# A change to a kernel

A Trainium2 kernel in Tile. Each change is traced through the code before it is run; then its result is given, and at the end why.

## The inputs

From the reference program:

~~~python
D_MODEL = 1024
BATCH = 1
SEQ = 512
DEPTH = 2
MLA_HEADS = 8
MLA_NOPE = 64
MLA_ROPE = 32
MLA_V = 64
MLA_Q_RANK = 768
MLA_KV_RANK = 256
DSA_HEADS = 4
DSA_DIM = 64
IDX_HEADS = 8
IDX_DIM = 32
DSA_TOPK_MAX = 256
RET_HEADS = 4
RET_DK = 64
RET_DV = 64
RET_CHUNK = 128
D_FF = 4 * D_MODEL
ROPE_THETA = 10000.0
EPS = 1e-6
Q_BLOCK = 128
MIX_WIDTH = MLA_HEADS * MLA_V + DSA_HEADS * DSA_DIM + RET_HEADS * RET_DV
MLA_COLS = (MLA_Q_RANK, MLA_KV_RANK, MLA_ROPE)
DSA_COLS = (DSA_HEADS * DSA_DIM, DSA_DIM, DSA_DIM, IDX_HEADS * IDX_DIM, IDX_DIM, IDX_HEADS)
RET_COLS = (RET_HEADS * RET_DK, RET_HEADS * RET_DK, RET_HEADS * RET_DV, RET_HEADS * RET_DV)
SPLITS = MLA_COLS + DSA_COLS + RET_COLS
IN_WIDTH = sum(SPLITS)
kernel_name = 'hymba_mla_dsa_retention_block'
_drawn_inputs = setup_inputs
def setup_inputs(seed: int = 0) -> dict:
    key = jax.random.key(seed)
    ks = jax.random.split(key, 16)
    def nrm(k, shape, scale):
        return jax.random.normal(k, shape, jnp.float32) * scale
    def gain(k, shape):
        return 1.0 + 0.05 * jax.random.normal(k, shape, jnp.float32)
    return {
        'x': nrm(ks[0], (BATCH, SEQ, D_MODEL), 1.0),
        'g_mix': gain(ks[1], (DEPTH, D_MODEL)),
        'w_in': nrm(ks[2], (DEPTH, D_MODEL, IN_WIDTH), D_MODEL ** -0.5),
        'g_q': gain(ks[3], (DEPTH, MLA_Q_RANK)),
        'w_uq': nrm(ks[4], (DEPTH, MLA_Q_RANK, MLA_HEADS * (MLA_NOPE + MLA_ROPE)), MLA_Q_RANK ** -0.5),
        'g_kv': gain(ks[5], (DEPTH, MLA_KV_RANK)),
        'w_ukv': nrm(ks[6], (DEPTH, MLA_KV_RANK, MLA_HEADS * (MLA_NOPE + MLA_V)), MLA_KV_RANK ** -0.5),
        'g_ret': gain(ks[7], (DEPTH, RET_HEADS * RET_DV)),
        'w_out': nrm(ks[8], (DEPTH, MIX_WIDTH, D_MODEL), MIX_WIDTH ** -0.5),
        'g_mlp': gain(ks[9], (DEPTH, D_MODEL)),
        'w_ff1': nrm(ks[10], (DEPTH, D_MODEL, D_FF), D_MODEL ** -0.5),
        'w_ff2': nrm(ks[11], (DEPTH, D_FF, D_MODEL), D_FF ** -0.5),
        'g_final': gain(ks[12], (D_MODEL,)),
    }
def setup_inputs(seed=0):
    import zlib
    import numpy as np
    out = dict(_drawn_inputs(seed))
    spreads = {}
    factors = {'g_q': 8.0, 'g_kv': 3.972, 'g_ret': 2.814}
    for name, (base, spread) in spreads.items():
        noise = np.random.default_rng([zlib.crc32(name.encode()), seed]).standard_normal(out[name].shape)
        drawn = base * np.exp(spread * noise) if base else spread * noise
        out[name] = __import__('jax').numpy.asarray(drawn.astype(out[name].dtype))
    for name, factor in factors.items():
        out[name] = (out[name] * factor).astype(out[name].dtype)
    return out
~~~

## The kernel

This version passes the check below.

~~~python
from collections import deque
import numpy as np
import concourse.bass as bass
import concourse.tile as tile
from concourse import mybir
from concourse._compat import with_exitstack
F32 = mybir.dt.float32
FR = mybir.dt.float32r
BF = mybir.dt.bfloat16
AF = mybir.ActivationFunctionType
ALU = mybir.AluOpType
AX = mybir.AxisListType
P = 128
T = 512
NB = 4
DEPTH = 2
KD = 8
EPS = 1e-6
LAG = 4
TOPN = 6
PEB = 3
GB = 17
PB = 6
HP_W = 100
HP_E = 60
LP_T = 200
FT = 1
WB = 4
TOPK = 128
NEG = -1e30
GONE = -3e38
IDX_SCALE = (8 ** -0.5) * (32 ** -0.5)
A_SCALE = 96 ** -0.5
B_SCALE = 64 ** -0.5
G_MIX, G_MLP, G_Q, G_KV, G_RET, G_LAYER = 0, 8, 16, 22, 24, 26
G_FIN = DEPTH * G_LAYER
T_C64, T_S64, T_C32, T_S32, T_CM, T_SM, T_RQ, T_RK = 0, 1, 2, 3, 4, 5, 6, 10
@with_exitstack
def trunk_kernel(ctx, tc, xT, gains, win, wtk, wuq, wukv, wout, wff1, wff2, tabs, cf, cb, outT):
    nc = tc.nc
    PS = bass.MemoryType.PSUM
    one = ctx.enter_context(tc.tile_pool(name="one", bufs=1))
    sb = ctx.enter_context(tc.tile_pool(name="sb", bufs=1))
    pp = ctx.enter_context(tc.tile_pool(name="pp", bufs=1, space=PS))
    dp = ctx.enter_context(tc.tile_pool(name="dp", bufs=1, space=bass.MemoryType.DRAM))
    xd = [dp.tile([P, T], F32, name=f"xd{k}") for k in range(KD)]
    count = {"n": 0, "w": 0}
    def nm(s):
        count["n"] += 1
        return f"{s}_{count['n']}"
    def S(tag, bufs, shape=None, dt=F32):
        return sb.tile(shape or [P, T], dt, tag=tag, bufs=bufs, name=nm(tag))
    def g_(dt=F32, shape=None):
        return S("g", GB, shape, dt)
    def x_():
        return S("x", 8)
    def u_(dt=FR):
        return S("u", 16, None, dt)
    def qk_():
        return S("qk", 8, [P, 2, T], FR)
    def p_():
        return S("p", PB, [P, 2, T], FR)
    def v_(shape):
        return S("v", 4, shape, FR)
    def tiny(w, tag="tiny", bufs=8, dt=F32):
        return sb.tile([P, w], dt, tag=tag, bufs=bufs, name=nm(tag))
    def mm_ps():
        return pp.tile([P, T], F32, tag="mm", bufs=3, name=nm("mm"))
    def sc_ps():
        return pp.tile([P, T], F32, tag="sc", bufs=3, name=nm("sc"))
    def o_ps():
        return pp.tile([P, T], F32, tag="o", bufs=2, name=nm("o"))
    def R(ap):
        return ap.bitcast(F32)
    def mm(out, lhsT, rhs, start, stop):
        nc.tensor.matmul(out, lhsT, rhs, start=start, stop=stop)
    def mm3(out, ah, al, bh, bl, start, stop):
        mm(out, ah, bh, start, False)
        mm(out, ah, bl, False, False)
        mm(out, al, bh, False, stop)
    nc.scalar.preload_act_table_set("natural_log_exp_and_others")
    gn = one.tile([P, G_FIN + 8], F32, name="gn")
    nc.sync.dma_start(gn, gains)
    x = [x_() for k in range(KD)]
    for k in range(KD):
        nc.sync.dma_start(x[k], xT[k])
    cft = one.tile([P, 640], F32, name="cft")
    nc.sync.dma_start(cft, cf)
    ident, cmq, m01, blk = cft[:, 0:128], cft[:, 128:256], cft[:, 256:512], cft[:, 512:640]
    cbt = one.tile([P, 1024], BF, name="cbt")
    nc.sync.dma_start(cbt, cb)
    id4, cq256, ck256 = cbt[:, 0:512], cbt[:, 512:768], cbt[:, 768:1024]
    idb = cbt[:, 0:128]
    ones = one.tile([P, 1], F32, name="ones")
    nc.gpsimd.memset(ones, 1.0)
    epst = one.tile([P, 1], F32, name="epst")
    nc.gpsimd.memset(epst, EPS)
    def gcol(i):
        return gn[:, i : i + 1]
    mode = {"hi": "a", "lo": "v"}
    def copy_fr(out, src, eng):
        if eng == "a":
            nc.scalar.activation(out, src, AF.Copy)
        elif eng == "p":
            nc.gpsimd.tensor_scalar(out, src, 1.0, 1.0, op0=ALU.mult, op1=ALU.mult)
        else:
            nc.vector.tensor_copy(out, src)
    def wchunk(src, width, parts=2):
        with tc.high_priority(HP_W):
            return wchunk_(src, width, parts)
    def wchunk_(src, width, parts):
        raw = S("wr", 2, [P, 1024])[:, :width]
        nc.sync.dma_start(raw, src)
        res = []
        w = width // parts
        for c in range(parts):
            hi, lo = S("wh", WB, None, FR)[:, :w], S("wl", WB, None, FR)[:, :w]
            rc = raw[:, c * w : (c + 1) * w]
            n = count["w"]
            count["w"] += 1
            copy_fr(hi, rc, mode["hi"][n % len(mode["hi"])])
            if mode["lo"][n % len(mode["lo"])] == "v":
                nc.vector.tensor_sub(lo, rc, R(hi))
            else:
                nc.gpsimd.tensor_sub(lo, rc, R(hi))
            res.append((hi, lo))
        return res
    def gemm(wsrc, kk, acts):
        kk = list(kk)
        parts = 2 if len(kk) > 2 else 1
        ch = wchunk(wsrc, len(kk) * P, parts)
        out = mm_ps()
        per = len(kk) // parts
        for j, k in enumerate(kk):
            ah, al = acts[k]
            h, l = ch[j // per]
            js = slice(j % per * P, j % per * P + P)
            mm3(out, h[:, js], l[:, js], ah, al, j == 0, j == len(kk) - 1)
        return out
    def split(src, hi, lo, eng="a"):
        copy_fr(hi, src, eng)
        nc.vector.tensor_sub(lo, src, R(hi))
    def rsqrt4(v, w):
        l = tiny(w)
        nc.scalar.activation(l, v, AF.Ln)
        y = tiny(w)
        nc.scalar.activation(y, l, AF.Exp, scale=-0.5)
        a = tiny(w)
        nc.vector.tensor_mul(a, y, y)
        nc.vector.tensor_mul(a, a, v)
        nc.vector.tensor_scalar(a, a, -0.5, 1.5, op0=ALU.mult, op1=ALU.add)
        nc.vector.tensor_mul(y, y, a)
        return y
    def stats(ss, dim, r2=None):
        ps = sc_ps()
        for b in range(NB):
            mm(ps[:, b : b + 1], ss[:, b * P : (b + 1) * P], ones, True, True)
        v = tiny(4)
        if r2 is None:
            nc.vector.tensor_scalar(v, ps[:, :4], 1.0 / dim, EPS, op0=ALU.mult, op1=ALU.add)
        else:
            nc.vector.scalar_tensor_tensor(v, ps[:, :4], 1.0 / dim, r2, op0=ALU.mult, op1=ALU.mult)
            nc.vector.tensor_scalar(v, v, EPS, None, op0=ALU.add)
        return rsqrt4(v, 4)
    def bcast(y, out):
        ps = sc_ps()
        for b in range(NB):
            nc.tensor.transpose(ps[:, b * P : (b + 1) * P], y[:, b : b + 1].to_broadcast([P, P]), ident)
        nc.scalar.activation(out, ps, AF.Copy)
    def sumsq_add(ss, src, first):
        if first:
            nc.scalar.activation(ss, src, AF.Square)
        else:
            s = g_()
            nc.scalar.activation(s, src, AF.Square)
            nc.gpsimd.tensor_add(ss, ss, s)
    def make_u(xk, gc):
        uh, ul = u_(), u_()
        nc.scalar.activation(uh, xk, AF.Copy, scale=gc)
        nc.vector.scalar_tensor_tensor(ul, xk, gc, R(uh), op0=ALU.mult, op1=ALU.subtract)
        return uh, ul
    def table(i):
        t = g_()
        nc.sync.dma_start(t, tabs[i])
        return t
    def rope(z, ct, st, swaps):
        zs = g_()
        for dst, src in swaps:
            nc.sync.dma_start(zs[dst], z[src])
        nc.gpsimd.tensor_mul(z, z, ct)
        nc.gpsimd.tensor_mul(zs, zs, st)
        nc.vector.tensor_add(z, z, zs)
        return z
    half = [(slice(0, 64), slice(64, 128)), (slice(64, 128), slice(0, 64))]
    odd = [(slice(0, P, 2), slice(1, P, 2)), (slice(1, P, 2), slice(0, P, 2))]
    mixed = []
    for r0, w in ((0, 32), (64, 16), (96, 16)):
        mixed.append((slice(r0, r0 + w), slice(r0 + w, r0 + 2 * w)))
        mixed.append((slice(r0 + w, r0 + 2 * w), slice(r0, r0 + w)))
    k8 = list(range(8))
    ss = S("ss", 1)
    for k in range(KD):
        if k == 0:
            nc.scalar.activation(ss, x[0], AF.Square)
        else:
            s = g_()
            nc.scalar.activation(s, x[k], AF.Square)
            nc.vector.tensor_add(ss, ss, s)
    pend = deque()
    pvs = {}
    def push(f):
        pend.append(f)
        while len(pend) > LAG:
            pend.popleft()()
    def flush():
        while pend:
            pend.popleft()()
    def pv_step(i, ph, pl, vh, vl, done):
        q0 = P * min(i, 2)
        if i == 0:
            pvs["o"], pvs["l"], pvs["h"] = o_ps(), vl, ph
        o = pvs["o"]
        mm(o[:, q0:], vh, ph, i == 0, False)
        mm(o[:, q0:], vh, pl, False, False)
        if i > 0:
            mm(o[:, q0:], vl, ph, False, False)
        if i == NB - 1:
            mm(o, pvs["l"], pvs["h"], False, True)
            done(o)
    def recip(y, s):
        nc.scalar.activation(y, s, AF.Ln)
        nc.scalar.activation(y, y, AF.Exp, scale=-1.0)
        nc.gpsimd.tensor_mul(s, s, y)
    xsrc = xT
    for l in range(DEPTH):
        G0 = l * G_LAYER
        mode.update(hi="a", lo="vvp")
        u = [make_u(x[k], gcol(G0 + G_MIX + k)) for k in range(KD)]
        rtok = tiny(4, "rtok", 2)
        y = stats(ss, 1024)
        nc.vector.tensor_copy(rtok, y)
        rb = g_()
        bcast(rtok, rb)
        def win_tile(n):
            return gemm(win[l, n], k8, u)
        def scaled(ps):
            z = g_()
            with tc.high_priority(HP_E):
                nc.vector.tensor_mul(z, ps, rb)
            return z
        z = scaled(win_tile(0))
        z = rope(z, table(T_CM), table(T_SM), mixed)
        kmh, kml = S("km", 2, None, FR), S("km", 2, None, FR)
        split(z, kmh, kml)
        kst = g_(FR, [96, T])
        nc.sync.dma_start(R(kst[0:32]), R(kmh[96:128]))
        nc.sync.dma_start(R(kst[32:64]), R(kmh[96:128]))
        nc.sync.dma_start(R(kst[64:96]), R(kml[96:128]))
        nc.gpsimd.memset(R(kmh[96:97]), -1.0)
        ct, st = table(T_C32), table(T_S32)
        qst = []
        for t in range(2):
            z = rope(scaled(win_tile(1 + t)), ct, st, half)
            qh, ql = g_(FR), g_(FR)
            split(z, qh, ql)
            s = v_([96, 4, 384])
            nc.sync.dma_start(R(s[0:32]), R(qh[:, P:]))
            nc.sync.dma_start(R(s[32:64]), R(ql[:, P:]))
            nc.sync.dma_start(R(s[64:96]), R(qh[:, P:]))
            qst.append(s)
        vth, vtl = v_([P, NB, 384]), v_([P, NB, 384])
        nc.gpsimd.memset(R(vth[:, :, 0:64]), 1.0)
        nc.gpsimd.memset(R(vtl[:, :, 0:64]), 0.0)
        wtok = tiny(32, "wtok", 1)
        tps = [mm_ps(), mm_ps(), o_ps(), o_ps()]
        for c in range(3):
            nk = min(3, KD - 3 * c)
            for j, (h_, l_) in enumerate(wchunk(wtk[l, c][:, : nk * 328], nk * 328, nk)):
                k = 3 * c + j
                ah, al = u[k]
                for b in range(NB):
                    bs = slice(b * P, (b + 1) * P)
                    mm3(tps[b][:, :328], ah[:, bs], al[:, bs], h_, l_, k == 0, k == KD - 1)
        for b in range(NB):
            o = tps[b]
            z = g_()
            with tc.high_priority(HP_E):
                nc.scalar.activation(z[:, :328], o[:, :328], AF.Copy, scale=rtok[:, b : b + 1])
            nc.vector.tensor_scalar(wtok[:, b * 8 : b * 8 + 8], z[:, 320:328], IDX_SCALE, None, op0=ALU.mult)
            mu = tiny(4)
            zv = z[:, 64:320].rearrange("p (h d) -> p h d", h=4)
            nc.vector.tensor_reduce(mu, zv, axis=AX.X, op=ALU.add)
            nc.vector.tensor_scalar(mu, mu, 1.0 / 64, None, op0=ALU.mult)
            nc.vector.tensor_sub(zv, zv, mu.rearrange("p (h o) -> p h o", o=1).to_broadcast([P, 4, 64]))
            split(z[:, :320], vth[:, b, 64:384], vtl[:, b, 64:384])
        mix = [(None, None)] * 8
        fill_top, fill_ret = deque(), deque()
        maskadd = [cq256, None, None, None]
        accs = [None]
        for j in range(1, NB):
            n = P * (j + 1)
            acc = g_()[:, :n]
            for h in range(8):
                ps = sc_ps()[:, :n]
                mm(ps, qst[h // 4][:, h % 4, (j - 1) * P : j * P], kst[:, :n], True, True)
                r = g_()[:, :n]
                nc.scalar.activation(r, ps, AF.Relu)
                wcol = wtok[:, j * 8 + h : j * 8 + h + 1]
                if h == 0:
                    nc.vector.tensor_scalar(acc, r, wcol, None, op0=ALU.mult)
                else:
                    nc.vector.scalar_tensor_tensor(acc, r, wcol, acc, op0=ALU.mult, op1=ALU.add)
            nc.vector.tensor_add(acc[:, j * P :], acc[:, j * P :], cmq)
            accs.append(acc)
        def top_round(j):
            with tc.high_priority(-LP_T):
                m8 = tiny(8, "m8", 6)
                nc.vector.max(m8, accs[j])
                nc.vector.match_replace(out=accs[j], in_to_replace=m8, in_values=accs[j], imm_value=GONE)
        def top_mask(j):
            ma = S(f"ma{j}", 1, [P, P * (j + 1)], BF)
            nc.vector.tensor_scalar(ma, accs[j], -2e38, NEG, op0=ALU.is_gt, op1=ALU.mult)
            maskadd[j] = ma
        for _ in range(TOPK // 8):
            for j in range(1, NB):
                fill_top.append((top_round, j))
        for j in range(1, NB):
            fill_top.append((top_mask, j))
        def filler(n_top, n_ret):
            for q, n in ((fill_top, n_top), (fill_ret, n_ret)):
                for _ in range(n):
                    if q:
                        f, *a = q.popleft()
                        f(*a)
        rqk = []
        sgs = [None, None]
        rts = [None, None]
        def rq_tile(pr, base, tb):
            z = rope(scaled(win_tile(base + pr)), table(tb + 2 * pr), table(tb + 2 * pr + 1), odd)
            a = qk_()
            split(z, a[:, 0], a[:, 1])
            rqk.append(a)
        def ret_score(pr, e, i):
            rq, rk = rqk[2 * pr], rqk[2 * pr + 1]
            rows = slice(64 * e, 64 * e + 64)
            q0 = P * min(i, 2)
            n = T - q0
            ps = sc_ps()[:, :n]
            ks = slice(i * P, (i + 1) * P)
            mm3(ps, rk[rows, 0, ks], rk[rows, 1, ks], rq[rows, 0, q0:], rq[rows, 1, q0:], True, True)
            pt = p_()[:, :, :n]
            ph, pl = pt[:, 0], pt[:, 1]
            split(ps, ph, pl)
            w = P if i < 3 else 2 * P
            mb = m01[:, 2 * P - w :].rearrange("p (o n) -> p o n", o=1).to_broadcast([P, 2, w])
            nc.gpsimd.tensor_mul(pt[:, :, :w], R(pt[:, :, :w]), mb)
            cs = slice(128 + P * pr, 256 + P * pr)
            push(lambda: pv_step(i, ph, pl, vth[:, i, cs], vtl[:, i, cs], lambda o: ret_done(pr, e, o)))
        def ret_done(pr, e, o):
            rows = slice(64 * e, 64 * e + 64)
            if e == 0:
                rts[pr] = g_()
            rt = rts[pr]
            nc.scalar.activation(rt[rows], o[rows], AF.Copy)
            if e == 0:
                return
            sg = sgs[pr]
            sq = g_()
            nc.scalar.activation(sq, rt, AF.Square)
            ps = sc_ps()
            mm(ps, blk, sq, True, True)
            yv = g_()
            nc.scalar.activation(yv, ps, AF.Ln, bias=epst)
            nc.scalar.activation(yv, yv, AF.Exp, scale=-0.5)
            nc.gpsimd.tensor_mul(sq, yv, yv)
            nc.vector.scalar_tensor_tensor(sq, ps, EPS, sq, op0=ALU.add, op1=ALU.mult)
            nc.gpsimd.tensor_scalar(sq, sq, -0.5, 1.5, op0=ALU.mult, op1=ALU.add)
            nc.gpsimd.tensor_mul(yv, yv, sq)
            nc.vector.scalar_tensor_tensor(rt, rt, gcol(G0 + G_RET + pr), yv, op0=ALU.mult, op1=ALU.mult)
            nc.gpsimd.tensor_mul(rt, rt, sg)
            mh, ml = g_(FR), g_(FR)
            split(rt, mh, ml)
            mix[6 + pr] = (mh, ml)
        dq = []
        def aq_tile(t):
            a = (qk_(), qk_())
            dq.append(a)
            nc.gpsimd.memset(R(a[0][64:96]), 0.0)
            z = rope(scaled(win_tile(9 + t)), table(T_C64), table(T_S64), half)
            qh, ql = g_(FR), g_(FR)
            split(z, qh, ql)
            nc.sync.dma_start(R(a[0][0:64]), R(qh))
            nc.sync.dma_start(R(a[1][0:64]), R(ql))
        def rg_tile(pr):
            sg = scaled(win_tile(7 + pr))
            e = g_()
            nc.vector.tensor_scalar(e, sg, -80.0, -1.0, op0=ALU.max, op1=ALU.mult)
            nc.scalar.activation(e, e, AF.Exp)
            nc.gpsimd.tensor_scalar(e, e, 1.0, 1.0, op0=ALU.mult, op1=ALU.add)
            nc.vector.reciprocal(e, e)
            nc.gpsimd.tensor_mul(sg, sg, e)
            sgs[pr] = sg
        class LowRank:
            def __init__(self, n0, cnt, gc, dim):
                self.n0, self.cnt, self.gc, self.dim = n0, cnt, gc, dim
                self.raws = []
                self.s2 = None
            def tile(self, t):
                if t == 0:
                    self.s2 = S("ss", 1)
                ps = win_tile(self.n0 + t)
                z = x_()
                nc.scalar.activation(z, ps, AF.Copy)
                sumsq_add(self.s2, z, t == 0)
                self.raws.append(z)
            def factor(self):
                r2 = tiny(4)
                nc.vector.tensor_mul(r2, rtok, rtok)
                y = stats(self.s2, self.dim, r2)
                f = tiny(4)
                nc.vector.tensor_mul(f, y, rtok)
                self.fb = g_()
                bcast(f, self.fb)
            def convert(self):
                res = []
                for t in range(self.cnt):
                    z = self.raws[t]
                    nc.vector.scalar_tensor_tensor(z, z, gcol(self.gc + t), self.fb, op0=ALU.mult, op1=ALU.mult)
                    h_, l_ = u_(), u_()
                    split(z, h_, l_, "a")
                    res.append((h_, l_))
                return res
        rq_tile(0, 3, T_RQ)
        filler(FT, 0)
        rq_tile(0, 5, T_RK)
        filler(FT, 0)
        for e in range(2):
            for i in range(NB):
                fill_ret.append((ret_score, 0, e, i))
        rq_tile(1, 3, T_RQ)
        filler(FT, 1)
        rq_tile(1, 5, T_RK)
        filler(FT, 1)
        for e in range(2):
            for i in range(NB):
                fill_ret.append((ret_score, 1, e, i))
        for t in range(2):
            rg_tile(t)
            filler(FT, 1)
        for t in range(2):
            aq_tile(t)
            filler(FT, 1)
        kv = LowRank(11, 2, G0 + G_KV, 256)
        for t in range(2):
            kv.tile(t)
            filler(FT, 1)
        kv.factor()
        cq = LowRank(13, 6, G0 + G_Q, 768)
        for t in range(6):
            cq.tile(t)
            filler(FT, 1)
        filler(0, 16)
        flush()
        cq.factor()
        kvn = kv.convert()
        uq = cq.convert()
        aug = [96, 32]
        rrow = [slice(64, 96), slice(0, 32)]
        krows = [slice(0, 97), slice(0, 128)]
        prow = [slice(0, 96), slice(0, 128)]
        mk = [(qk_(), qk_()) for _ in range(2)]
        mq = {}
        for e in range(2):
            if e:
                nc.gpsimd.memset(R(mk[e][0][32:64]), 0.0)
                nc.gpsimd.memset(R(mk[e][1][32:64]), 0.0)
            nc.gpsimd.memset(R(mk[e][0][aug[e] : aug[e] + 1]), -1.0)
            for i, km in enumerate((kmh, kml)):
                for pr in range(2):
                    nc.sync.dma_start(R(mk[e][i][rrow[e], pr]), R(km[64:96]))
        vv = []
        wk = []
        def round_head(rd):
            vh, vl = v_([P, NB, 2, 192]), v_([P, NB, 2, 192])
            for pr in range(2):
                nc.gpsimd.memset(R(vh[:, :, pr, 64:128]), 1.0)
                nc.gpsimd.memset(R(vl[:, :, pr, 64:128]), 0.0)
            vv.append((vh, vl))
            z = g_()
            ps = gemm(wuq[l, 4 + rd], range(6), uq)
            nc.scalar.activation(z, ps, AF.Copy)
            z = rope(z, table(T_C32), table(T_S32), half)
            rh, rl = g_(FR), g_(FR)
            split(z, rh, rl)
            wk.append((rh, rl))
            ((wkh, wkl),) = wchunk(wukv[l, rd][:, 512:], 512, 1)
            for b in range(NB):
                ps = mm_ps()[:, :256]
                for k in range(2):
                    ah, al = kvn[k]
                    vs = slice(k * 256, 256 + k * 256)
                    mm3(ps, ah[:, b * P : (b + 1) * P], al[:, b * P : (b + 1) * P], wkh[:, vs], wkl[:, vs],
                        k == 0, k == 1)
                dsth = vh[:, b].rearrange("p r (e d) -> p r e d", e=3)[:, :, 0:3:2]
                dstl = vl[:, b].rearrange("p r (e d) -> p r e d", e=3)[:, :, 0:3:2]
                src = ps.rearrange("p (r e d) -> p r e d", r=2, e=2)
                nc.scalar.activation(dsth, src, AF.Copy)
                nc.vector.tensor_sub(dstl, src, R(dsth))
        def pair_q(gp):
            rd, pr = divmod(gp, 2)
            psq = gemm(wuq[l, gp], range(6), uq)
            psk = gemm(wukv[l, rd][:, pr * 256 : pr * 256 + 256], range(2), kvn)
            for e in range(2):
                mq[gp, e] = q = (S("x", 8, None, FR), S("x", 8, None, FR))
                for i in range(2):
                    if e:
                        nc.gpsimd.memset(R(q[i][32:64]), 0.0)
                    nc.sync.dma_start(R(q[i][rrow[e]]), R(wk[rd][i][2 * pr + e : 128 : 4]))
            mtp = tiny(8)
            for e in range(2):
                rows = slice(64 * e, 64 * e + 64)
                q = mq[gp, e]
                split(psq[rows], q[0][rows], q[1][rows])
                split(psk[rows], mk[e][0][rows, pr], mk[e][1][rows, pr])
                kr = prow[e]
                ps = sc_ps()
                for j in range(2):
                    o = ps[:, 256 * j : 256 * j + 256]
                    mm(o, q[0][kr, j * P : (j + 1) * P], mk[e][0][kr, pr, :256], True, False)
                    if j == 0:
                        mm(o, idb, cq256, False, True)
                    else:
                        mm(o[:, P:], idb, cq256[:, :P], False, True)
                nc.vector.tensor_reduce(mtp[:, 4 * e : 4 * e + 2],
                                        ps.rearrange("p (j k) -> p j k", j=2), axis=AX.X, op=ALU.max)
                for j in (2, 3):
                    n = P * (j + 1)
                    ps = sc_ps()[:, :n]
                    mm(ps, q[0][kr, j * P : (j + 1) * P], mk[e][0][kr, pr, :n], True, False)
                    mm(ps[:, j * P :], idb, cq256[:, :P], False, True)
                    nc.vector.tensor_reduce(mtp[:, 4 * e + j : 4 * e + j + 1], ps, axis=AX.X, op=ALU.max)
            ps = sc_ps()
            nc.tensor.transpose(ps[0:8, 0:P], mtp, ident)
            mr = sb.tile([16, P], FR, tag="mr", bufs=2, name=nm("mr"))
            nc.scalar.activation(mr[0:8], ps[0:8, 0:P], AF.Copy)
            for e in range(2):
                nc.sync.dma_start(R(mq[gp, e][0][aug[e] : aug[e] + 1]), R(mr[4 * e : 4 * e + 4]))
        oss = {}
        def pair_done(gp, e, o):
            s = oss[gp] if e else g_()
            oss[gp] = s
            nc.scalar.activation(s[64 * e : 64 * e + 64], o[64 - 64 * e : 128 - 64 * e], AF.Copy)
            oss[gp, e] = o
            if e == 0:
                return
            y = g_()
            recip(y, s)
            for e in range(2):
                rows = slice(64 * e, 64 * e + 64)
                nc.vector.tensor_mul(y[rows], oss[gp, e][rows], y[rows])
            nc.vector.scalar_tensor_tensor(s, s, 2.0, y, op0=ALU.subtract, op1=ALU.mult)
            mt_ = qk_()
            mh, ml = mt_[:, 0], mt_[:, 1]
            nc.scalar.activation(mh, s, AF.Copy, scale=-1.0)
            nc.vector.scalar_tensor_tensor(ml, s, -1.0, R(mh), op0=ALU.mult, op1=ALU.subtract)
            mix[gp] = (mh, ml)
        def pair_attn(gp):
            rd, pr = divmod(gp, 2)
            vh, vl = vv[rd]
            for e in range(2):
                qh, ql = mq[gp, e]
                kh, kl = mk[e][0][:, pr], mk[e][1][:, pr]
                kr, k1 = krows[e], prow[e]
                cs = slice(64 * e, 64 * e + 128)
                for i in range(NB):
                    q0 = P * min(i, 2)
                    n = T - q0
                    ks = slice(i * P, (i + 1) * P)
                    ps = sc_ps()[:, :n]
                    mm(ps, kh[kr, ks], qh[kr, q0:], True, False)
                    mm(ps, kh[k1, ks], ql[k1, q0:], False, False)
                    if i < 3:
                        mm(ps[:, :P], idb, ck256[:, P:], False, False)
                    else:
                        mm(ps, idb, ck256, False, False)
                    mm(ps, kl[k1, ks], qh[k1, q0:], False, True)
                    pe = S("pe", PEB)[:, :n]
                    nc.scalar.activation(pe, ps, AF.Exp, scale=A_SCALE)
                    pt = p_()[:, :, :n]
                    ph, pl = pt[:, 0], pt[:, 1]
                    split(pe, ph, pl, "p")
                    push(lambda i=i, ph=ph, pl=pl, e=e, cs=cs: pv_step(
                        i, ph, pl, vh[:, i, pr, cs], vl[:, i, pr, cs], lambda o: pair_done(gp, e, o)))
        def dsa_max():
            mt = tiny(16, "mt", 2)
            mtv = mt.rearrange("p (h j) -> p j h", j=NB)
            for j in range(NB):
                n = max(2, j + 1) * P
                per = T // n
                for h0 in range(0, 4, per):
                    ps = sc_ps()
                    for h in range(h0, h0 + per):
                        o = ps[:, (h - h0) * n : (h - h0 + 1) * n]
                        mm(o, dq[h // 2][0][0:64, h % 2, j * P : (j + 1) * P], kmh[0:64, :n], True, False)
                        mm(o, idb, maskadd[j][:, :n], False, True)
                    nc.vector.tensor_reduce(mtv[:, j, h0 : h0 + per],
                                            ps[:, : per * n].rearrange("p (h k) -> p h k", h=per),
                                            axis=AX.X, op=ALU.max)
            ps = sc_ps()
            nc.tensor.transpose(ps[0:16, 0:P], mt, ident)
            mr = sb.tile([16, P], FR, tag="mr", bufs=2, name=nm("mr"))
            nc.scalar.activation(mr, ps[0:16, 0:P], AF.Copy)
            for t in range(2):
                nc.sync.dma_start(R(dq[t][0][96:97]), R(mr[8 * t : 8 * t + 8]))
        def dsa_all():
            for t in (4, 5):
                mix[t] = (g_(FR), g_(FR))
            dsa_o = [None]
            def dsa_pv(j, i, ph, pl):
                if i == 0:
                    dsa_o[0] = o_ps()
                o = dsa_o[0]
                mm3(o, vth[:, i, 0:128], vtl[:, i, 0:128], ph, pl, i == 0, i == j)
                if i < j:
                    return
                js = slice(j * P, (j + 1) * P)
                hs = slice(64, 128)
                s, y, oh = g_(), g_(), g_()
                nc.scalar.activation(s[hs], o[0:64], AF.Copy)
                recip(y[hs], s[hs])
                nc.vector.tensor_mul(y[hs], o[hs], y[hs])
                nc.vector.scalar_tensor_tensor(s[hs], s[hs], 2.0, y[hs], op0=ALU.subtract, op1=ALU.mult)
                oh = oh.bitcast(FR)
                nc.scalar.activation(oh[hs], s[hs], AF.Copy, scale=-1.0)
                s4 = s[hs].rearrange("p (t e n) -> p t e n", t=2, e=2)
                h4 = oh[hs].rearrange("p (t e n) -> p t e n", t=2, e=2)
                for h in range(4):
                    rows = slice(64 * (h % 2), 64 * (h % 2) + 64)
                    nc.scalar.activation(mix[4 + h // 2][0][rows, js], s4[:, h // 2, h % 2], AF.Copy, scale=-1.0)
                    nc.vector.scalar_tensor_tensor(mix[4 + h // 2][1][rows, js], s4[:, h // 2, h % 2], -1.0,
                                                   R(h4[:, h // 2, h % 2]), op0=ALU.mult, op1=ALU.subtract)
            def dsa_score(j, i):
                js = slice(j * P, (j + 1) * P)
                ps = sc_ps()
                ks = slice(i * P, (i + 1) * P)
                for t in range(2):
                    pt = ps[:, t * 256 : t * 256 + 256]
                    mm(pt, kmh[0:97, ks], dq[t][0][0:97, :, js], True, False)
                    mm(pt, kmh[0:64, ks], dq[t][1][0:64, :, js], False, False)
                    mm(pt, maskadd[j][:, ks], id4[:, :256], False, False)
                    mm(pt, kml[0:64, ks], dq[t][0][0:64, :, js], False, True)
                pe = S("pe", PEB)
                nc.scalar.activation(pe, ps, AF.Exp, scale=B_SCALE)
                pp_ = p_()
                ph, pl = pp_[:, 0], pp_[:, 1]
                split(pe, ph, pl, "p")
                push(lambda: dsa_pv(j, i, ph, pl))
            for j in range(NB):
                for i in range(j + 1):
                    dsa_score(j, i)
        round_head(0)
        pair_q(0)
        pair_q(1)
        filler(TOPN, 0)
        pair_attn(0)
        filler(60, 0)
        dsa_max()
        pair_attn(1)
        dsa_all()
        round_head(1)
        pair_q(2)
        pair_q(3)
        pair_attn(2)
        pair_attn(3)
        flush()
        ss = S("ss", 1)
        x = [x_() for _ in range(KD)]
        for n in range(KD):
            nc.sync.dma_start(x[n], xsrc[n])
        for n in range(KD):
            ps = gemm(wout[l, n], (6, 7, 4, 5, 0, 1, 2, 3), mix)
            nc.vector.tensor_add(x[n], x[n], ps)
            sumsq_add(ss, x[n], n == 0)
        mode.update(hi="ap", lo="v")
        u = [make_u(x[k], gcol(G0 + G_MLP + k)) for k in range(KD)]
        y = stats(ss, 1024)
        y2 = tiny(4)
        nc.vector.tensor_mul(y2, y, y)
        r2b = g_()
        bcast(y2, r2b)
        ss = S("ss", 1)
        for c in range(4):
            act = []
            for f in range(8):
                ps = gemm(wff1[l, c * 8 + f], k8, u)
                r = g_()
                nc.scalar.activation(r, ps, AF.Relu)
                a = qk_()
                nc.scalar.activation(a[:, 0], r, AF.Square)
                nc.gpsimd.tensor_mul(r, r, r)
                nc.vector.tensor_sub(a[:, 1], r, R(a[:, 0]))
                act.append((a[:, 0], a[:, 1]))
            for n in range(KD):
                ps = gemm(wff2[l, c, n], k8, act)
                t = g_()
                nc.vector.tensor_mul(t, ps, r2b)
                if c < 3:
                    nc.gpsimd.tensor_add(x[n], x[n], t)
                else:
                    nc.vector.tensor_add(x[n], x[n], t)
                    if l + 1 < DEPTH:
                        nc.sync.dma_start(xd[n], x[n])
                    sumsq_add(ss, x[n], n == 0)
        xsrc = xd
    y = stats(ss, 1024)
    rbf = g_()
    bcast(y, rbf)
    for k in range(KD):
        t = g_()
        nc.vector.scalar_tensor_tensor(t, x[k], gcol(G_FIN + k), rbf, op0=ALU.mult, op1=ALU.mult)
        nc.sync.dma_start(outT[k], t)
def _constants():
    import ml_dtypes
    def cs(d):
        inv = (10000.0 ** (-np.arange(0, d, 2) / d)).astype(np.float32)
        ang = (np.arange(T, dtype=np.float32)[:, None] * inv[None, :]).astype(np.float64)
        return np.cos(ang).T, np.sin(ang).T
    def block(d, h):
        c, s = (np.repeat(t, h, 0) for t in cs(d))
        return np.concatenate([c, c]), np.concatenate([-s, s])
    def pairs(d):
        c, s = (np.repeat(t, 2, 0) for t in cs(d))
        s = s.copy()
        s[0::2] *= -1
        return c, s
    lg = np.log1p(-np.exp2(-5.0 - np.arange(4, dtype=np.float32)), dtype=np.float32).astype(np.float64)
    pos = np.arange(T, dtype=np.float64)
    tabs = [*block(64, 2), *block(32, 4)]
    for one, two in zip(block(64, 1), block(32, 1)):
        tabs.append(np.concatenate([one, two, two]))
    c64, s64 = pairs(64)
    for sign, scale in ((1.0, 1.0), (-1.0, 64.0 ** -0.5)):
        for pr in range(2):
            dec = [np.exp(sign * pos * lg[2 * pr + e]) * scale for e in range(2)]
            tabs.append(np.concatenate([c64 * dec[0], c64 * dec[1]]))
            tabs.append(np.concatenate([s64 * dec[0], s64 * dec[1]]))
    tabs = np.stack(tabs).astype(np.float32)
    i = np.arange(P)
    ident = np.eye(P)
    cmq = np.where(i[None, :] <= i[:, None], 0.0, NEG)
    c01 = (i[:, None] <= i[None, :]).astype(np.float64)
    m01 = np.concatenate([np.zeros((P, P)), c01], 1)
    blk = np.kron(np.eye(2), np.full((64, 64), 1.0 / 64))
    cf = np.concatenate([ident, cmq, m01, blk], 1).astype(np.float32)
    ckk = np.where(i[:, None] <= i[None, :], 0.0, NEG)
    full = np.full((P, P), NEG)
    cb = np.concatenate([np.tile(ident, (1, 4)), cmq, full, full, ckk], 1).astype(ml_dtypes.bfloat16)
    return tabs, cf, cb
def _pack(w):
    K, N = w.shape
    return w.reshape(K // P, P, N // P, P).transpose(2, 1, 0, 3).reshape(N // P, P, K)
def _heads(cols, d, h):
    return cols.reshape(-1, h, 2, d // 2).transpose(0, 2, 3, 1).reshape(-1)
def _interleave(cols, d):
    return cols.reshape(-1, 2, d // 2).transpose(0, 2, 1).reshape(-1)
def _layout(inputs):
    f = {k: np.ascontiguousarray(np.asarray(v)) for k, v in inputs.items()}
    o = np.cumsum([0, 768, 256, 32, 256, 64, 64, 256, 32, 8, 256, 256, 256, 256])
    cq, ckv, kr, aq, ak, av, qi, ki, wi, rq, rk, rv, rg = [np.arange(o[i], o[i + 1]) for i in range(13)]
    perm = np.concatenate([ak, kr, ki, _heads(qi, 32, 4), _interleave(rq, 64), _interleave(rk, 64), rg,
                           _heads(aq, 64, 2), ckv, cq])
    tperm = np.concatenate([av, rv, wi])
    uqc = np.arange(768).reshape(8, 96)
    uqperm = np.concatenate([uqc[:, :64].reshape(-1), _heads(uqc[:, 64:].reshape(-1), 32, 4)])
    ukc = np.arange(1024).reshape(8, 128)
    kcols, vcols = ukc[:, :64].reshape(-1), ukc[:, 64:].reshape(-1)
    d = {}
    d["xT"] = np.ascontiguousarray(f["x"][0].T).reshape(KD, P, T)
    gs = []
    for l in range(DEPTH):
        for n in ("g_mix", "g_mlp", "g_q", "g_kv", "g_ret"):
            gs.append(f[n][l].reshape(-1, P).T)
    gs.append(f["g_final"].reshape(-1, P).T)
    d["gains"] = np.concatenate(gs, 1)
    L = range(DEPTH)
    d["win"] = np.stack([_pack(f["w_in"][l][:, perm]) for l in L])
    wtk = np.zeros((DEPTH, 9, P, 328), np.float32)
    for l in L:
        wtk[l, :8] = f["w_in"][l][:, tperm].reshape(KD, P, 328)
    d["wtk"] = wtk.reshape(DEPTH, 3, 3, P, 328).transpose(0, 1, 3, 2, 4).reshape(DEPTH, 3, P, 984)
    d["wuq"] = np.stack([_pack(f["w_uq"][l][:, uqperm]) for l in L])
    wk = np.stack([_pack(f["w_ukv"][l][:, kcols]) for l in L]).reshape(DEPTH, 2, 2, P, 256)
    wk = wk.transpose(0, 1, 3, 2, 4).reshape(DEPTH, 2, P, 512)
    wv = np.stack([f["w_ukv"][l][:, vcols].reshape(2, P, 2, 256).transpose(2, 1, 0, 3).reshape(2, P, 512)
                   for l in L])
    d["wukv"] = np.concatenate([wk, wv], 3)
    mo = np.concatenate([np.arange(t * P, (t + 1) * P) for t in (6, 7, 4, 5, 0, 1, 2, 3)])
    d["wout"] = np.stack([_pack(f["w_out"][l][mo]) for l in L])
    d["wff1"] = np.stack([_pack(f["w_ff1"][l]) for l in L])
    d["wff2"] = np.stack([np.stack([_pack(f["w_ff2"][l][c * 1024 : (c + 1) * 1024]) for c in range(4)])
                          for l in L])
    d["tabs"], d["cf"], d["cb"] = _constants()
    return {k: np.ascontiguousarray(v) for k, v in d.items()}
def kernel(**inputs):
    import concourse.bacc as _bacc
    from concourse.bass_utils import run_bass_kernel_spmd as _run
    d = _layout(inputs)
    nc = _bacc.Bacc("TRN2", target_bir_lowering=False, num_devices=1)
    args = {k: nc.dram_tensor("in_" + k, v.shape, mybir.dt.from_np(v.dtype), kind="ExternalInput").ap()
            for k, v in d.items()}
    args["outT"] = nc.dram_tensor("out_t", (KD, P, T), F32, kind="ExternalOutput").ap()
    with tile.TileContext(nc) as tc:
        trunk_kernel(tc, **args)
    r = _run(nc, [{"in_" + k: v for k, v in d.items()}], core_ids=[0])
    return np.ascontiguousarray(r.results[0]["out_t"].reshape(KD * P, T).T).reshape(1, T, KD * P)
~~~

## The check

Each version is built for the chip and then run in the instruction-level simulator with its race detector on. The run must end, and the outputs must be finite and agree with the reference within bounds. A version can fail by a data race, a semaphore race, a deadlock, NaN or inf, wrong values, a read of memory that it has not written, or a refusal by the build. The simulator fills memory that was never written with NaN and refuses most reads of bytes that still belong to an earlier tile. Tile gives a tile its slot at its first write; tiles of one tag take their slots in the order in which the code first writes them, while other ready work may be reordered; a deadlock over slots is found when the kernel is built. The race detector takes semaphore waits and drains, with what follows from them, as order. Queue order serves between TensorE's matmuls and transposes, except in the row-tile case below; on another engine it does not order a compute instruction's write after an earlier compute instruction's read, whatever the distance. It also counts as data races, when nothing orders them, two engines on one PSUM bank and 32-partition quadrant, reads included; two matmuls from different row tiles of one tiling mode into one bank and quadrant; and two Pool instructions in which different Q7 cores both read or both write the same 16 partitions, the cores being counted from each operand's start partition. A wait on an engine's compute instruction covers its earlier compute instructions. Most reads of SBUF or PSUM bytes last written under another tensor's name are refused, padding included.

## Change 1, to the kernel above

~~~diff
--- before.py
+++ after.py
@@ -378,7 +378,7 @@
             nc.gpsimd.tensor_mul(yv, yv, sq)
             nc.vector.scalar_tensor_tensor(rt, rt, gcol(G0 + G_RET + pr), yv, op0=ALU.mult, op1=ALU.mult)
             nc.gpsimd.tensor_mul(rt, rt, sg)
-            mh, ml = g_(FR), g_(FR)
+            mh, ml = u_(), u_()
             split(rt, mh, ml)
             mix[6 + pr] = (mh, ml)
         dq = []
@@ -421,12 +421,12 @@
                 nc.vector.tensor_mul(f, y, rtok)
                 self.fb = g_()
                 bcast(f, self.fb)
-            def convert(self):
+            def convert(self, alloc):
                 res = []
                 for t in range(self.cnt):
                     z = self.raws[t]
                     nc.vector.scalar_tensor_tensor(z, z, gcol(self.gc + t), self.fb, op0=ALU.mult, op1=ALU.mult)
-                    h_, l_ = u_(), u_()
+                    h_, l_ = alloc(FR), alloc(FR)
                     split(z, h_, l_, "a")
                     res.append((h_, l_))
                 return res
@@ -459,11 +459,10 @@
         for t in range(6):
             cq.tile(t)
             filler(FT, 1)
-        filler(0, 16)
-        flush()
+            if t == 0:
+                kvn = kv.convert(g_)
         cq.factor()
-        kvn = kv.convert()
-        uq = cq.convert()
+        uq = cq.convert(u_)
         aug = [96, 32]
         rrow = [slice(64, 96), slice(0, 32)]
         krows = [slice(0, 97), slice(0, 128)]
@@ -480,19 +479,12 @@
                     nc.sync.dma_start(R(mk[e][i][rrow[e], pr]), R(km[64:96]))
         vv = []
         wk = []
-        def round_head(rd):
+        def round_v(rd):
             vh, vl = v_([P, NB, 2, 192]), v_([P, NB, 2, 192])
             for pr in range(2):
                 nc.gpsimd.memset(R(vh[:, :, pr, 64:128]), 1.0)
                 nc.gpsimd.memset(R(vl[:, :, pr, 64:128]), 0.0)
             vv.append((vh, vl))
-            z = g_()
-            ps = gemm(wuq[l, 4 + rd], range(6), uq)
-            nc.scalar.activation(z, ps, AF.Copy)
-            z = rope(z, table(T_C32), table(T_S32), half)
-            rh, rl = g_(FR), g_(FR)
-            split(z, rh, rl)
-            wk.append((rh, rl))
             ((wkh, wkl),) = wchunk(wukv[l, rd][:, 512:], 512, 1)
             for b in range(NB):
                 ps = mm_ps()[:, :256]
@@ -506,10 +498,23 @@
                 src = ps.rearrange("p (r e d) -> p r e d", r=2, e=2)
                 nc.scalar.activation(dsth, src, AF.Copy)
                 nc.vector.tensor_sub(dstl, src, R(dsth))
+        def round_rope(rd):
+            z = g_()
+            ps = gemm(wuq[l, 4 + rd], range(6), uq)
+            nc.scalar.activation(z, ps, AF.Copy)
+            z = rope(z, table(T_C32), table(T_S32), half)
+            rh, rl = g_(FR), g_(FR)
+            split(z, rh, rl)
+            wk.append((rh, rl))
+        def pair_k(gp):
+            rd, pr = divmod(gp, 2)
+            psk = gemm(wukv[l, rd][:, pr * 256 : pr * 256 + 256], range(2), kvn)
+            for e in range(2):
+                rows = slice(64 * e, 64 * e + 64)
+                split(psk[rows], mk[e][0][rows, pr], mk[e][1][rows, pr])
         def pair_q(gp):
             rd, pr = divmod(gp, 2)
             psq = gemm(wuq[l, gp], range(6), uq)
-            psk = gemm(wukv[l, rd][:, pr * 256 : pr * 256 + 256], range(2), kvn)
             for e in range(2):
                 mq[gp, e] = q = (S("x", 8, None, FR), S("x", 8, None, FR))
                 for i in range(2):
@@ -521,7 +526,6 @@
                 rows = slice(64 * e, 64 * e + 64)
                 q = mq[gp, e]
                 split(psq[rows], q[0][rows], q[1][rows])
-                split(psk[rows], mk[e][0][rows, pr], mk[e][1][rows, pr])
                 kr = prow[e]
                 ps = sc_ps()
                 for j in range(2):
@@ -658,17 +662,25 @@
             for j in range(NB):
                 for i in range(j + 1):
                     dsa_score(j, i)
-        round_head(0)
+        round_v(0)
+        pair_k(0)
+        filler(0, 16)
+        flush()
+        round_rope(0)
         pair_q(0)
+        pair_k(1)
         pair_q(1)
         filler(TOPN, 0)
         pair_attn(0)
         filler(60, 0)
         dsa_max()
+        round_v(1)
+        pair_k(2)
+        round_rope(1)
         pair_attn(1)
+        pair_q(2)
         dsa_all()
-        round_head(1)
-        pair_q(2)
+        pair_k(3)
         pair_q(3)
         pair_attn(2)
         pair_attn(3)
@@ -809,7 +821,7 @@
     args = {k: nc.dram_tensor("in_" + k, v.shape, mybir.dt.from_np(v.dtype), kind="ExternalInput").ap()
             for k, v in d.items()}
     args["outT"] = nc.dram_tensor("out_t", (KD, P, T), F32, kind="ExternalOutput").ap()
-    with tile.TileContext(nc) as tc:
+    with tile.TileContext(nc, schedule_with_timeline_sim=True) as tc:
         trunk_kernel(tc, **args)
     r = _run(nc, [{"in_" + k: v for k, v in d.items()}], core_ids=[0])
     return np.ascontiguousarray(r.results[0]["out_t"].reshape(KD * P, T).T).reshape(1, T, KD * P)
~~~

### Trace

1. Hunks in order.
 - `ret_done`: `mh, ml` move from tag `g` to tag `u` (16 slots).
 - `convert(self, alloc)`: `kvn` (4 tiles) goes to `g`, `uq` (12) stays in `u`.
 - The `cq` loop: `kvn` is converted after `t == 0`; `filler(0, 16)` and `flush()` leave this place.
 - `round_head` splits into `round_v` (tags `v`, `wr`/`wh`/`wl`, `mm`) and `round_rope` (`wr`/`wh`/`wl`, `mm`, `g`).
 - `psk` and its splits move from `pair_q` to `pair_k`, which writes `mk`.
 - Main order: the remaining ret scores come after `round_v(0)` and `pair_k(0)`; `round_v(1), pair_k(2), round_rope(1)` come before `pair_attn(1)`; `pair_q(2)` comes before `dsa_all()`.
 - `TileContext` takes `schedule_with_timeline_sim=True`.

2. Tag `u`. The 16 tiles of `u` serve `win_tile` through `cq.tile(5)`. Ret scores go out one per `filler(FT, 1)`: two in the rq/rk part, two after rg, two after aq, two after kv, six after cq, 14 in all. With `LAG = 4`, push 12 pops PV 8, so `ret_done(0, 1, o)` comes after `cq.tile(3)`. Its `u_()` needs a slot while tiles 4 and 5 still read all 16. Do those gemms depend on `mix[6]`? They need `wr`, `wh`, `wl`, `mm`, `x` and one `g` for `sumsq_add`, none of which is queued behind a `u` first write. The `u` sequence afterwards is 2 + 12 + 2 = 16, which fits exactly once `win_tile(18)` is done.

3. Tag `g` near there, 17 slots. Held: `rb` 1, `accs` 3, `sgs` 2, `rts` 2, `kvn` 4, `sq` and `yv` 2, which is 14 with all of them counted at once. The square in `sumsq_add` is released on its own. Three slots are left, so this place moves.

4. `kvn` early: `kv.factor()` precedes the loop and writes `self.fb`, and `kv.raws` has both entries. `convert(g_)` calls `g_(FR)`, whose first parameter is the dtype; `u_(FR)` likewise. The shapes are `[P, T]`, as before.

5. Tag `qk`, 8 slots: `rqk` 4 and `dq` 4. `mk` asks for four while ret scores 15 and 16 (pair 1) still come later in the code. The pair 0 scores are all issued, so `rqk[0]`, `rqk[1]` are released and hold `mk[0]`; `mk[1]` waits for `rqk[2]`, `rqk[3]`. Do scores 15 and 16 wait on `mk[1]`? They take `sc` and `p`, and their PVs take `o`. `round_v(0)` and `pair_k(0)` take `mm`, and neither takes `sc`, `p`, `o` or `g`. A stalled `pair_k(0)` holds one `mm` bank only, so the scores proceed and the slots come free.

6. `mk` contents. `pair_k(2)` writes `mk[e][i][rows, 0]`, last read by the scores of `pair_attn(0)`, which are emitted directly and not by a pending lambda. `pair_attn(1)` reads `pr = 1`. `pair_k(3)` rewrites `pr = 1` after `pair_attn(1)`. The rope and -1 rows are untouched. Data order here is right.

7. Tag `v`, 4 slots, first writes in code order: `qst[0]`, `qst[1]`, `vth`, `vtl`, `vv[0]` (2), `vv[1]` (2). The `qst` tiles are dead after the indexer, so `vv[0]` takes their slots. Now `round_v(1)` stands before `pair_attn(1)` and `dsa_all()`. At that place who still has readers to come?
 - `vth`, `vtl`: `mm3(o, vth[:, i, 0:128], vtl[:, i, 0:128], ...)` in every `dsa_pv`.
 - `vv[0]`: `vh[:, i, pr, cs]` in every PV of `pair_attn(1)`, and also the four e = 1 PVs of `pair_attn(0)`, still in `pend`.
 All four slots are held. Before the change, `round_head(1)` came after `dsa_all()`, whose pushes had popped every PV on `vv[0]`, so two slots could come free. Now the first write of `vv[1]`, `nc.gpsimd.memset(R(vh[:, :, pr, 64:128]), 1.0)`, must wait for later work.

8. Waiting alone is not a deadlock, since ready work may pass. Does that later work need anything queued behind `round_v(1)`? Tag `mm` has 3 slots. `round_v(1)` asks for four banks, b = 0..3. Each is emptied by `nc.scalar.activation(dsth, src, AF.Copy)` into `vh`, which has no slot. Banks b = 0, 1, 2 fill and stay held; b = 3 waits; behind it in tag order wait `psk` of `pair_k(2)` and `ps` of `round_rope(1)`.

9. `round_rope(1)` has `z = g_()`, first written by the copy out of that `ps`. It cannot be written, so every `g` tile first written later in the code waits too: the swap tile, the tables, `rh`, `rl`, and everything emitted during `pair_attn(1)`.

10. What does `pair_attn(1)` need from `g`? In `pair_attn(0)`, pushes 5 to 8 pop the four e = 0 PVs, so `pair_done(0, 0, o)` has written its `s` already. The e = 1 PVs pop during the first four pushes of `pair_attn(1)`, after `round_rope(1)`. The last calls `pair_done(0, 1, o)`, which has `y = g_()` and then `nc.vector.tensor_mul(y[rows], oss[gp, e][rows], y[rows])`. This `y` is behind `z`. Both `o` tiles of pair 0 are read by that multiply, and tag `o` has 2 slots, so both stay held.

11. The first PV of pair 1 takes `o_ps()` and needs one of them. The ring is therefore: `vv[1]` waits for `vv[0]` or `vth`/`vtl`; `vv[0]` waits for the PVs of pair 1; those wait for an `o` slot; that waits for `y` of `pair_done(0, 1)`; `y` waits in `g` order for `z` of `round_rope(1)`; `z` waits for an `mm` bank; the banks wait for `vv[1]`. The other way out, through `vth`/`vtl`, needs `dsa_pv`, which needs `o` slots later still. No alternative schedule breaks the ring, as first writes of one tag keep code order.

12. Does some earlier point already release `vv[0]`? No: `vh` of `vv[0]` is one tile for both pairs, so its release awaits the pair 1 readers.

13. Remaining places. `pair_q(2)` takes four `x` slots after pair 0's four are read by `pair_attn(0)`; it reads `wk[1]` and `mk` of pair 2, both written before it. The `schedule_with_timeline_sim` argument is handled in lines that are not printed; a priority or timing choice cannot add a slot.

14. Weighing: data contents, names and shapes hold in the moved reads, and the `u`, `g` and `qk` changes fit. The slot ring of step 11 in layer 0 is certain and is met when the schedule is built, before any execution. The forecast is a deadlock over the `v` slots, closed through `mm`, `g` and `o`.

Verdict before the run: it deadlocks (chance of passing: 4 in 100).

### Result

The version deadlocked.

~~~text
DeadlockException: Deadlock detected!
Tile v_560_2291 (needed by I-2293, InstMemset from kernel.py::485) is waiting for a slot of tag 'v' of pool 'sb' (bufs=4); all of that tag's slots are held by v_406_1692, v_407_1693, v_78_347, v_79_348.
Tile wr_686_2858 (needed by I-2859, InstDMACopy from kernel.py::113) is waiting for a slot of tag 'wr' of pool 'sb' (bufs=2); all of that tag's slots are held by wr_614_2520, wr_682_2841.
Tile wh_615_2522 (needed by I-2524, InstActivation from kernel.py::103) is waiting for a slot of tag 'wh' of pool 'sb' (bufs=4); all of that tag's slots are held by wh_563_2299, wh_570_2341, wh_575_2359, wh_577_2363.
Tile mm_568_2330 (needed by I-2331, InstMatmult from kernel.py::76) is waiting for a slot of tag 'mm' of pool 'pp' (bufs=3); all of that tag's slots are held by mm_565_2303, mm_566_2312, mm_567_2321.
Tile o_603_2475 (needed by I-2476, InstMatmult from kernel.py::76) is waiting for a slot of tag 'o' of pool 'pp' (bufs=2); all of that tag's slots are held by o_505_2099, o_588_2411.
Tile p_609_2498 (needed by I-2499, InstTensorScalarPtr from kernel.py::105) is waiting for a slot of tag 'p' of pool 'sb' (bufs=6); all of that tag's slots are held by p_587_2408, p_591_2421, p_594_2434, p_597_2447, p_602_2472, p_606_2485.
If the tiles on a line above must be live at the same time, raise bufs= for their tag or give some of them another tag.
  line 824, in kernel: with tile.TileContext(nc, schedule_with_timeline_sim=True) as tc:
~~~

## Trying a fix

Step 11 found this ring. `v_560` is the first tile of `vv[1]`; `v_406`, `v_407` are `vv[0]` and `v_78`, `v_79` are `vth`, `vtl`. `mm_568` is its fourth bank, and `o_603` waits on pair 0's `o_505`, `o_588`. Only `round_v(1)` stands too early.

~~~diff
--- before.py
+++ after.py
@@ -675,5 +675,4 @@
         filler(60, 0)
         dsa_max()
-        round_v(1)
         pair_k(2)
         round_rope(1)
@@ -681,4 +680,5 @@
         pair_q(2)
         dsa_all()
+        round_v(1)
         pair_k(3)
         pair_q(3)
~~~

After `dsa_all()` every PV on `vv[0]` has been popped, so `vv[1]` gets its slots while `mm`, `g` and `o` drain ahead of it. Tag `g` is the new risk: `kvn` 4, `wk[1]` 2, two `s` waiting for `qk`, `mix[4]` and `mix[5]` 4, and 3 temporaries make 15 of 17. The early `pair_q(2)` finds pair 0's `x` slots free. The unprinted scheduler mode remains the main doubt. Chance of passing: 85 in 100.

The patched version passed the check.

The run confirms that the schedule now builds and the outputs pass; it says nothing of a chip, where the patched version was not run. The patch cures the ring. It gives up the early value projection of round 1 ahead of `pair_attn(1)`, while the early `pair_k(2)`, `round_rope(1)` and `pair_q(2)` stay. No run tests the other hunks alone, and the slot count for `g` is not proven by it.

## Why change 1 failed

The rule that decides is that first writes of one tag keep code order, so a tile that cannot get a slot holds back the later first writes of its tag. It comes from how Tile hands out slots, not from the chip. Before the change, `round_head(1)` stood after `dsa_all()`, whose ten pushes with `LAG = 4` had popped every PV on `vv[0]`; none of those readers lay behind the new tiles.

On a chip. The build stops while the instructions are being ordered, so no program exists and nothing reaches a chip.

The trace in hindsight. The forecast was right. Step 7 decided it by listing the readers of all four `v` slots; steps 8 to 11 closed the ring. Step 3's list leaves out `self.fb = g_()`, but its count of 14 stands: the last reader of that tile comes before the first write of the third `kvn` tile, and `sq` and `yv` come later still. The first result left open how the early `kvn` and the moved `u` tiles behave; the patched version keeps both and passes. The `g` link of steps 9 and 10 remains inferred from the order rule, as no `g` line is printed. Step 13 left the scheduling argument to unprinted lines; the patched version keeps it too.

To carry over. When a block that first-writes a full tag is moved ahead of the last readers of that tag's tiles, list every later step those readers need, and check whether any waits behind the moved block, in the order of any tag or for its data, deferred pushes included.
